# A change to a kernel

A Trainium2 kernel in Tile. Each change is traced through the code before it is run; then its result is given, and at the end why.

## The inputs

From the reference program:

~~~python
D_MODEL = 2048
BATCH = 1
SEQ = 256
DEPTH = 1
DEC_BATCH = 8
DEC_SEQ = 8
PAST_LEN = 2048
PAGE_SIZE = 128
W_A = D_MODEL // 4
N_HEADS_A = 4
CONV_K = 31
W_B = D_MODEL // 4
N_HEADS_B = 4
HEAD_B = W_B // N_HEADS_B
CHUNK = 128
W_C = D_MODEL // 2
SSM_GROUP = 16
N_GROUPS_C = W_C // SSM_GROUP
SSM_STATE = 64
W_MIX = W_A + W_B + W_C
D_IN = 2 * W_A + 2 * W_B + W_C
D_FF = -(-(8 * D_MODEL) // (3 * 256)) * 256
EPS = 1e-6
LOG_DT_MIN = -6.907755
LOG_DT_MAX = -2.302585
kernel_name = "hymba_conv_gmlp_s5_decode_step"
_first_inputs = setup_inputs
_narrow_inputs = setup_inputs
~~~

The reference program's inputs, by name, type and shape:

~~~text
x_prompt: float32 [1, 256, 2048]
x_sample: float32 [8, 8, 2048]
state_conv: float32 [1, 8, 30, 512]
state_ssm_re: float32 [1, 8, 64, 64]
state_ssm_im: float32 [1, 8, 64, 64]
g_mix: float32 [1, 2048]
w_in: float32 [1, 2048, 3072]
conv_w: float32 [1, 31, 512]
conv_b: float32 [1, 512]
ln_a_g: float32 [1, 512]
ln_a_b: float32 [1, 512]
ln_v_g: float32 [1, 512]
ln_v_b: float32 [1, 512]
w_s: float32 [1, 4, 128, 128]
b_s: float32 [1, 4, 128]
a_re: float32 [1, 64, 64]
a_im: float32 [1, 64, 64]
log_dt: float32 [1, 64]
b_re: float32 [1, 64, 64, 16]
b_im: float32 [1, 64, 64, 16]
c_re: float32 [1, 64, 16, 64]
c_im: float32 [1, 64, 16, 64]
d_skip: float32 [1, 64, 16]
w_glu: float32 [1, 64, 16, 32]
b_glu: float32 [1, 64, 32]
w_out: float32 [1, 2048, 2048]
g_ffn: float32 [1, 2048]
w_gu: float32 [1, 2048, 11264]
w_down: float32 [1, 5632, 2048]
g_final: float32 [2048]
~~~

## The kernel

This version passes the check below. Parts that the changes do not touch are left out, as marked.

~~~python
import math
from contextlib import ExitStack
import concourse.bass as bass
import concourse.tile as tile
from concourse import mybir
from concourse.masks import make_identity
F32 = mybir.dt.float32
F32R = mybir.dt.float32r
I32 = mybir.dt.int32
AF = mybir.ActivationFunctionType
ALU = mybir.AluOpType
PSUM = bass.MemoryType.PSUM
NT = 320
NP = 256
KC = 16
EPS = 1e-6
MAGIC = 12582912.0
MULT, ADD, SUB = ALU.mult, ALU.add, ALU.subtract
FF_BLOCKS = [(0, 16), (16, 32), (32, 44)]
SQH = math.sqrt(0.5)
GAP = 3
ORDER = "C0 C1 C2 C3 K0 C4 C5 C6 C7 K1 A2 U0 A3 U1 K2 V K3 U2 U3".split()
ZS, ZW, Z4 = 288, 596, 592
def build(nc, tc, I, O):
    with ExitStack() as ctx:
        ctx.enter_context(tc.manual_schedule())
        _build(ctx, nc, tc, I, O)
class Vec:
    def __init__(self, v):
        self.v, self.t = v, 0.0
    def _add(self, out, fixed, per):
        n = 1
        for d in out.shape[1:]:
            n *= d
        self.t += max(fixed + per * n, 0.19)
    def tensor_tensor(self, out, a, b, op):
        self._add(out, 0.068, 0.00104)
        return self.v.tensor_tensor(out, a, b, op=op)
    def scalar_tensor_tensor(self, out, a, s, b, op0, op1):
        self._add(out, 0.129, 0.00104)
        return self.v.scalar_tensor_tensor(out, a, s, b, op0=op0, op1=op1)
    def tensor_scalar(self, out, a, s1, s2, op0, op1=None):
        self._add(out, 0.129, 0.0006)
        if op1 is None:
            return self.v.tensor_scalar(out, a, s1, s2, op0=op0)
        return self.v.tensor_scalar(out, a, s1, s2, op0=op0, op1=op1)
    def tensor_copy(self, out, a):
        self._add(out, 0.068, 0.00104)
        return self.v.tensor_copy(out, a)
    def bn_stats(self, out, a):
        self._add(a, 0.068, 0.00104)
        return self.v.bn_stats(out, a)
    def bn_aggr(self, out, a):
        self.t += 0.1
        return self.v.bn_aggr(out, a)
    def reciprocal(self, out, a):
        self._add(out, 0.068, 0.0063)
        return self.v.reciprocal(out, a)
class Later:
    def __init__(self, v):
        self.v, self.ops = v, []
    def __getattr__(self, name):
        return lambda *a, **k: self.ops.append(lambda: getattr(self.v, name)(*a, **k))
class Wait:
    def __init__(self, n):
        self.n = n
class Task:
    def __init__(self, prio, gen):
        self.prio, self.gen, self.due, self.done = prio, gen, 0, False
class Side:
    def __init__(self, vec):
        self.vec, self.live, self.now, self.pe = vec, [], 0, 0.0
    def add(self, prio, gen):
        t = Task(prio, gen)
        self.live.append(t)
        self.live.sort(key=lambda x: x.prio)
        return t
    def step(self, t):
        try:
            y = next(t.gen)
        except StopIteration:
            t.done = True
            self.live.remove(t)
            return None
        if isinstance(y, Wait):
            t.due = self.now + y.n
        return y
    def run(self):
        self.now += 1
        for t in list(self.live):
            if t.prio < 1 and t.due <= self.now and not t.done:
                self.step(t)
        skip = None
        while self.vec.t <= self.pe:
            ready = [t for t in self.live if t.due <= self.now and t.prio >= 1]
            if not ready:
                break
            t = ready[0]
            if t is skip:
                if len(ready) > 1 and ready[1].prio < GAP:
                    t = ready[1]
                else:
# ... lines 103 to 105 left out
    def until(self, cond):
        while not cond():
            self.now += 1
            for t in list(self.live):
                if t.due <= self.now and not t.done:
                    self.step(t)
    def finish(self, t):
        self.until(lambda: t.done)
def _build(ctx, nc, tc, I, O):
    A, G, T = nc.scalar, nc.gpsimd, nc.tensor
    V = Vec(nc.vector)
    side = Side(V)
    wp = ctx.enter_context(tc.tile_pool(name="w", bufs=3))
    ap4 = ctx.enter_context(tc.tile_pool(name="a4", bufs=12))
    kp = ctx.enter_context(tc.tile_pool(name="k", bufs=1))
    dp = ctx.enter_context(tc.tile_pool(name="d", bufs=2, space=bass.MemoryType.DRAM))
    pacc = ctx.enter_context(tc.tile_pool(name="pacc", bufs=3, space=PSUM))
    psm = ctx.enter_context(tc.tile_pool(name="psm", bufs=2, space=PSUM))
    psc = ctx.enter_context(tc.tile_pool(name="psc", bufs=3, space=PSUM))
    mixers = ExitStack()
    mp = mixers.enter_context(tc.tile_pool(name="mix", bufs=1))
    def acc():
        return pacc.tile([128, 512], F32, tag="acc", name="acc")
    def sm():
        return psm.tile([128, 512], F32, tag="sm", name="sm")
    def sc():
        return psc.tile([128, 512], F32, tag="sc", name="sc")
    def a4(dt, name):
        return ap4.tile([128, 4, NT], dt, tag="a4", name=name)
    def tmp(tag, shape=(128, NT), dt=F32, bufs=1):
        return mp.tile(list(shape), dt, tag=tag, name=tag, bufs=bufs)
    units = []
    S = {}
    def unit(src, n, mm, cost, pre=None, post=None, whole=False, early=None):
        units.append(dict(src=src, n=n, mm=mm, cost=cost, pre=pre, post=post, whole=whole, early=early))
    def halves(u, n):
        return (slice(0, n // 2), slice(n // 2, n)) if u < 5 else (slice(0, n),)
    def load(u):
        if u < len(units):
            d = units[u]
            d["raw"] = wp.tile([128, d["n"]], F32, tag="raw", name="raw")
            for o in halves(2 * u, d["n"]):
                nc.sync.dma_start(d["raw"][:, o], d["src"][:, o])
    def split_hi(u):
        if u < len(units):
            d = units[u]
            d["hi"] = wp.tile([128, d["n"]], F32 if d["whole"] else F32R, tag="hi", name="hi")
            for o in halves(u, d["n"]):
                A.activation(d["hi"][:, o], d["raw"][:, o], AF.Copy)
    def split_lo(u):
        if u < len(units) and not units[u]["whole"]:
            d = units[u]
            d["lo"] = wp.tile([128, d["n"]], F32R, tag="lo", name="lo", bufs=2)
            for o in halves(u, d["n"]):
                V.tensor_tensor(d["lo"][:, o], d["raw"][:, o], d["hi"][:, o].bitcast(F32), op=SUB)
    class Box:
        ps = None
    def tile_units(src, rows, post, need=None, psum=acc):
        n = src.shape[1] // 128
        box = Box()
        def make(u, m):
            def pre():
                if need is not None:
                    need()
                if u == 0:
                    box.ps = psum()
            def mm(hi, lo, a, b):
                r = rows()
                ps = box.ps[:, :NT]
                for j in range(a, b):
                    c = slice(j * 128, j * 128 + 128)
                    T.matmul(ps, hi[:, c], r[u + j][0], start=u + j == 0, stop=False)
                    T.matmul(ps, hi[:, c], r[u + j][1], start=False, stop=False)
                for j in range(a, b):
                    T.matmul(ps, lo[:, j * 128:j * 128 + 128], r[u + j][0], start=False, stop=u + j == n - 1)
# ... lines 181 to 188 left out
    def add_tile(*a, **k):
        for x in tile_units(*a, **k):
            unit(*x)
    zero = tmp("g1")[:, 0:128]
    nc.vector.memset(zero, 0.0)
    wps = psm.tile([128, 512], F32, tag="sm", name="wps")
    for _ in range(11):
        T.matmul(wps[:, 0:128], zero, zero, start=True, stop=True)
    gcols = kp.tile([128, 3, KC], F32, name="gcols")
    nc.scalar.dma_start(gcols, I["gcols"])
    epst = kp.tile([128, 1], F32, name="epst")
    nc.vector.memset(epst, EPS)
    warm = kp.tile([128, 1], F32, name="warm")
    A.activation(warm, epst, AF.Copy)
    xs = [a4(F32, "x") for _ in range(4)]
    def x_load(q, j, n):
        nc.sync.dma_start(xs[q][:, j:j + n, :], I["xT"][:, 4 * q + j:4 * q + j + n, :])
    prm = tmp("t2", (128, 256))[:, 0:96].rearrange("p (a b) -> p a b", a=3)
    nc.gpsimd.dma_start(prm, I["s5p"])
    cv = tmp("cv", (128, 4, 3))
# ... lines 209 to 213 left out
    hb = tmp("hb", (128, 4, 1))
    def samples(row):
        return row[:, ZS:ZS + 304].rearrange("p (s t) -> p s t", s=8)
    ones128 = kp.tile([128, 128], F32, name="ones128")
    G.memset(ones128, 1.0 / 128)
    ident = kp.tile([128, 128], F32, name="ident")
    make_identity(nc, ident)
    bds = []
    zrows = [dp.tile([128, ZW], F32, tag="zr", name="zr", bufs=4) for _ in range(4)]
# ... lines 223 to 228 left out
    dks = [dp.tile([128, 224], F32, tag="dk", name="dk") for _ in range(2)]
    for t in dks:
        nc.scalar.dma_start(t[:, 0:96], zero[:, 0:96])
    cent = kp.tile([128, 128], F32, name="cent")
    id32 = kp.tile([128, 32], F32, name="id32")
    def inv_sqrt(pool, var, shape, tag, neg, n=1.0):
        big = "is" if shape[1] == NT else "ic"
        r0 = pool.tile(shape, F32, tag=big + "0", name=big + "0")
        A.activation(r0, var, AF.Abs_reciprocal_sqrt, bias=epst[:, 0:1], scale=1.0 / n)
        t = pool.tile(shape, F32, tag=big + "1", name=big + "1")
# ... lines 239 to 244 left out
        r = pool.tile(shape, F32, tag=tag, name=tag) if tag else r0
        V.scalar_tensor_tensor(r, t, 1.5, r0, op0=SUB, op1=MULT)
        yield None
        return r
    E = Later(V)
    cnt = [0]
    ppb = tmp("wv", (128, 1536))
    def pt(shape=(128, 32)):
        n = 1
        for d in shape[1:]:
            n *= d
        o = cnt[0]
        cnt[0] += n
        assert cnt[0] <= 1344
        v = ppb[:, o:o + n]
        return v if len(shape) == 2 else v.rearrange("p (a b) -> p a b", a=shape[1])
    def round_(out, x):
        E.tensor_scalar(out, x, MAGIC, None, op0=ADD)
        E.tensor_scalar(out, out, MAGIC, None, op0=SUB)
    def stt(out, a, s, b, op0, op1):
        E.scalar_tensor_tensor(out, a, s, b, op0=op0, op1=op1)
# ... lines 266 to 268 left out
        E.tensor_scalar(n, xc, 1.4426950408889634, None, op0=MULT)
# ... lines 270 to 272 left out
        cs = [1.0 / math.factorial(k) for k in range(8, 0, -1)]
        E.tensor_scalar(p, r, cs[0], None, op0=MULT)
        for c in cs[1:]:
            stt(p, p, c, r, ADD, MULT)
        E.tensor_scalar(n, n, 127.0, 8388608.0, op0=ADD, op1=MULT)
# ... lines 278 to 285 left out
    E.tensor_tensor(da, dt, ar, op=MULT)
    E.tensor_tensor(th, dt, ai, op=MULT)
# ... lines 288 to 302 left out
    E.tensor_tensor(r2, rr, rr, op=MULT)
    cs = [(-1) ** (k // 2) / math.factorial(k) for k in range(15, 1, -2)]
    E.tensor_scalar(sp, r2, cs[0], None, op0=MULT)
# ... lines 306 to 309 left out
    E.tensor_scalar(hf, k5, 0.5, None, op0=MULT)
    round_(fr, hf)
    E.tensor_tensor(fr, hf, fr, op=SUB)
    E.tensor_tensor(fr, fr, fr, op=MULT)
    E.tensor_scalar(fr[:, 0, :], fr[:, 0, :], -8.0, 1.0, op0=MULT, op1=ADD)
    E.tensor_scalar(fr[:, 1, :], fr[:, 1, :], 8.0, 1.0, op0=MULT, op1=SUB)
    E.tensor_tensor(sp, sp, fr, op=MULT)
# ... lines 317 to 322 left out
    pr, kk = pt(), tmp("kk", (128, 2, 32))
    rd = tmp("oc")[:, 0:32]
    def rd_params(V):
        den, d2 = (tmp(t)[:, 0:32] for t in ("g1", "g2"))
        V.tensor_tensor(den, ar, ar, op=MULT)
        V.tensor_tensor(d2, ai, ai, op=MULT)
        V.tensor_tensor(den, den, d2, op=ADD)
        V.reciprocal(rd, den)
        V.tensor_tensor(d2, den, rd, op=MULT)
        V.tensor_scalar(d2, d2, -1.0, 2.0, op0=MULT, op1=ADD)
        V.tensor_tensor(rd, rd, d2, op=MULT)
    def k_params():
        abi = pw[:, 1, 1, :]
        E.tensor_scalar(pr, pw[:, 0, 1, :], 1.0, None, op0=SUB)
        E.tensor_tensor(u1, pr, ar, op=MULT)
        E.tensor_tensor(u2, abi, ai, op=MULT)
        E.tensor_tensor(u1, u1, u2, op=ADD)
        E.tensor_tensor(kk[:, 0, :], u1, rd, op=MULT)
        E.tensor_tensor(u1, abi, ar, op=MULT)
        E.tensor_tensor(u2, pr, ai, op=MULT)
        E.tensor_tensor(u1, u1, u2, op=SUB)
        E.tensor_tensor(kk[:, 1, :], u1, rd, op=MULT)
# ... lines 345 to 347 left out
    def cmul(o, x, y):
        n = o.stop - o.start
        v1, v2 = (v[:, 0:n] for v in (w1, w2))
        xr, xi = (pw[:, i, x:x + 1, :].to_broadcast([128, n, 32]) for i in range(2))
        E.tensor_tensor(v1, xr, pw[:, 0, y, :], op=MULT)
        E.tensor_tensor(v2, xi, pw[:, 1, y, :], op=MULT)
        E.tensor_tensor(pw[:, 0, o, :], v1, v2, op=SUB)
        E.tensor_tensor(v1, xr, pw[:, 1, y, :], op=MULT)
        E.tensor_tensor(v2, xi, pw[:, 0, y, :], op=MULT)
        E.tensor_tensor(pw[:, 1, o, :], v1, v2, op=ADD)
# ... lines 358 to 364 left out
    for n in (1, 2, 4):
        x = [apw[:, 2 - i, :, 0:n] for i in range(2)]
        y = [apw[:, 2 - i, :, n - 1:n].to_broadcast([128, 32, n]) for i in range(2)]
        v1, v2 = apu[:, 0, :, 0:n], apu[:, 1, :, 0:n]
        for i, j, op in ((0, 0, SUB), (1, 1, ADD)):
# ... lines 370 to 373 left out
    def params():
        for i, f in enumerate(E.ops[8:]):
            f()
            if i + 8 == kk_done:
                S["kk"] = True
            if i % 3 == 2:
                yield Wait(1)
                while V.t > side.pe + 1.5:
                    yield Wait(1)
        S["params"] = True
    def bc(x, n=16):
        return x.unsqueeze(len(x.shape)).to_broadcast(list(x.shape) + [n])
    xh, xl = [a4(F32R, "xh") for _ in range(4)], [a4(F32R, "xl") for _ in range(4)]
    hrows = [(xh[k // 4][:, k % 4, :], xl[k // 4][:, k % 4, :]) for k in range(KC)]
    def x_split(q, a=0, b=4):
        for j in range(a, b):
            g = gcols[:, 0, 4 * q + j:4 * q + j + 1]
            A.activation(xh[q][:, j, :], xs[q][:, j, :], AF.Copy, scale=g)
            V.scalar_tensor_tensor(xl[q][:, j, :], xs[q][:, j, :], g, xh[q][:, j, :].bitcast(F32), op0=MULT, op1=SUB)
    def norm_task():
        b, c = tmp("H", (128, 2, 4, NT)), tmp("U", (128, 2, 4, NT))
        sq = [b[:, 0], b[:, 1], c[:, 0], c[:, 1]]
        s = sq[0]
        for i in range(4):
            A.activation(sq[i], xs[i], AF.Square)
            yield Wait(1)
        V.tensor_tensor(s, s, sq[1], op=ADD)
        yield Wait(3)
        V.tensor_tensor(sq[2], sq[2], sq[3], op=ADD)
        yield Wait(3)
        V.tensor_tensor(s, s, sq[2], op=ADD)
        yield Wait(3)
        V.tensor_tensor(s[:, 0:2, :], s[:, 0:2, :], s[:, 2:4, :], op=ADD)
        yield Wait(1)
        V.tensor_tensor(s[:, 0, :], s[:, 0, :], s[:, 1, :], op=ADD)
        xs.clear()
        S["m"] = [a4(F32, "m") for _ in range(4)]
        ssq = s[:, 0, :]
        yield Wait(4)
        pv = sm()
        T.matmul(pv[:, :NT], ones128, ssq, start=True, stop=True)
        yield None
        S["rstd"] = yield from inv_sqrt(mp, pv[:, :NT], [128, NT], "rs", False, 16.0)
        pc = sm()
        for b_, o in enumerate((0, 128, 192)):
            T.matmul(pc[:, b_:b_ + 1], ssq[:, o:o + 128], ones128[:, 0:1], start=True, stop=True)
        yield Wait(2)
        S["rcol"] = yield from inv_sqrt(mp, pc[:, 0:3], [128, 3], "rc", False, 16.0)
    stage = [None] * 8
    S["of"] = 0
    def post_gate(h):
        def f(ps):
            side.until(lambda: "rstd" in S)
            gs = S["gs", h] = tmp("gs", bufs=2)
            V.tensor_tensor(gs, ps, S["rstd"], op=MULT)
            A.activation(gs, gs, AF.Tanh, scale=0.5)
        return f
    def post_val(h):
        def f(ps):
            row, gs, r = S["row", h], S["gs", h], S["rstd"]
            V.scalar_tensor_tensor(gs, gs, 1.0, ps, op0=ADD, op1=MULT)
            V.scalar_tensor_tensor(row[:, 30:286], gs[:, 0:NP], 0.5, r[:, 0:NP], op0=MULT, op1=MULT)
            V.scalar_tensor_tensor(samples(row)[:, :, 30:38], gs[:, NP:].rearrange("p (s t) -> p s t", s=8), 0.5,
                                   r[:, NP:].rearrange("p (s t) -> p s t", s=8), op0=MULT, op1=MULT)
            side.add(0.3, conv_in(h))
        return f
    def row_load(h):
        S["row", h] = tmp("row", (128, ZW), bufs=2)
        G.dma_start(S["row", h], I["rows"][h])
    def conv_in(h):
        row = zrows[h]
        yield Wait(2)
        G.dma_start(row, S["row", h])
        yield Wait(5)
        if h < 2:
            row_load(h + 2)
        while h and ("k", h - 1) not in S:
            yield Wait(1)
        z4 = S["z4", h] = tmp("z4", (128, 4, Z4))
        base = row[0:1, 0:1]
        for g in range(4):
            G.dma_start(z4[:, g], bass.AP(tensor=base.tensor, offset=base.offset + 32 * g * ZW,
                                           ap=[[1, 4], [ZW, 32], [1, Z4]]))
    def k_pre(h):
        def f():
            side.until(lambda: ("z4", h) in S)
            S["kps", h] = acc()
        return f
    def k_mm(h):
        def f(w, i):
            ps, z4 = S["kps", h], S["z4", h]
            o, n = (0, NP) if i < 3 else (NP, 64)
            taps = ((0, 1, 2), (3, 4, 5), (6, 7), range(8))[i]
            for j in taps:
                for g in range(4):
                    c = slice(32 * g, 32 * g + 32)
                    if i < 3:
                        x = z4[:, g, 4 * j:4 * j + NP]
                    else:
                        x = z4[:, g, ZS:ZS + 304].rearrange("p (s t) -> p s t", s=8)[:, :, 4 * j:4 * j + 8]
                    T.matmul(ps[c, o:o + n], w[:, 32 * (8 * g + j):32 * (8 * g + j) + 32], x,
                             start=j == 0, stop=j == 7, tile_position=(0, 32 * g))
        return f
    def k_post(h):
        def fn():
            side.until(lambda: S["of"] < 7)
            S["of"] += 1
            f = tmp("of", bufs=7)
            A.activation(f, S["kps", h][:, :NT], AF.Identity, bias=cv[:, h, 0:1])
            S["k", h] = True
            side.add(0.9, mix_a(h, f))
            if h == 3:
                b_load()
        return fn
    def mix_a(h, f):
        while h and ("tail", h - 1) not in S:
            yield Wait(1)
        yield Wait(2)
        yc = sm()
        T.matmul(yc[:, :NT], cent, f, start=True, stop=True)
        side.pe += 0.53
        side.add(3, mix_a_tail(h, yc, f))
    def mix_a_tail(h, yc, o):
        A.activation(o, yc[:, :NT], AF.Square)
        yield Wait(2)
        var = sm()
        T.matmul(var[:, :NT], ones128, o, start=True, stop=True)
        side.pe += 0.53
        yield Wait(2)
        r = yield from inv_sqrt(mp, var[:, :NT], [128, NT], None, True)
        V.tensor_tensor(r, yc[:, :NT], r, op=MULT)
        A.activation(o, r, AF.Tanh, scale=nhg[:, h, :], bias=hb[:, h, :])
        A.activation(r, r, AF.Identity, scale=nhg[:, h, :], bias=hb[:, h, :])
        yield Wait(2)
        V.scalar_tensor_tensor(o, o, 1.0, r, op0=ADD, op1=MULT)
        S["tail", h] = True
        stage[h] = o
    def a_units(h):
        ps = acc if h else sc
        return (tile_units(I["win"][8 + 2 * h], lambda: hrows, post_gate(h), psum=ps),
                tile_units(I["win"][9 + 2 * h], lambda: hrows, post_val(h), psum=ps))
    def post_cu(ct):
        def f(ps):
            side.until(lambda: "rstd" in S)
            if ct == 0:
                S["U"] = tmp("U", (128, 8, 4, 80))
            us, U = tmp("zc", (128, 4, 80), bufs=3), S["U"]
            for t, o in ((slice(0, NP), us[:, :, 0:64]), (slice(NP, NT), us[:, :, 64:80])):
                x, y = (z[:, t].rearrange("p (b r j) -> p j r b", b=8, j=4) for z in (ps, S["rstd"]))
                V.tensor_tensor(o.rearrange("p j (r b) -> p j r b", b=8), x, y, op=MULT)
            if ct % 2 == 0:
                S["du"] = dp.tile([128, 2, 4, 80], F32, tag="du", name="du")
            du = S["du"]
            side.add(0.1, u_layout(ct, us, du))
        return f
    def u_layout(ct, us, du):
        U = S["U"]
        yield Wait(2)
        nc.sync.dma_start(du[:, ct % 2], us)
        if ct % 2 == 1:
            yield Wait(5)
            for j in range(4):
                nc.sync.dma_start(U[32 * j:32 * j + 32, ct - 1:ct + 1],
                            du[:, :, j, :].rearrange("(p g) t q -> g t p q", p=4))
            S["U due", ct // 2] = side.now + 4
    def bb_task():
        while "kk" not in S:
            yield Wait(1)
        bb = S["bb"] = tmp("bb", (128, 2, 32, 16))
        w12 = tmp("H", (128, 2, 32, 16))
        w1, w2 = w12[:, 0], w12[:, 1]
        kr, ki = bc(kk[:, 0, :]), bc(kk[:, 1, :])
        for o, x, y, op in ((0, 0, 1, SUB), (1, 1, 0, ADD)):
            V.tensor_tensor(w1, kr, bld[:, x], op=MULT)
# ... lines 548 to 551 left out
            yield None
        while "params" not in S:
            yield Wait(1)
        side.add(0.6, c_states())
        side.add(0.7, c_mats())
    def powers(E, bd, ct, src, p0, step, tags):
        n, s0 = (3, 0) if step < 0 else (4, 1)
        sl = slice(p0, None if p0 + n * step < 0 else p0 + n * step, step)
        q = slice(4 * ct, 4 * ct + 4)
        def pb(ri):
            return bc(pw[:, ri, sl, q].rearrange("p s q -> p q s"))
        def xb(ri):
            return src[:, ri].unsqueeze(2).to_broadcast([128, 4, n, 16])
        for o, x, y, op in ((0, 0, 1, SUB), (1, 1, 0, ADD)):
            t_ = tags[2 * o:2 * o + 2] if len(tags) == 4 else tags
# ... lines 567 to 578 left out
    def power0(bd, src, slot):
        for g in range(2):
            s = slice(64 * g, 64 * g + 64)
            A.activation(bd[s, :, :, slot, g, :], src[s], AF.Copy)
    def cat(x):
        return x.rearrange("p j g c -> p (j g c)")
    def c_raw(ct):
        for k in (ct, ct + 1):
            if k < 8 and ("craw", k) not in S:
                S["craw", k] = tmp("craw", (128, 2, 4, 16), bufs=2)
                nc.gpsimd.dma_start(S["craw", k], I["s5c"][:, :, 4 * k:4 * k + 4, :])
        return S["craw", ct]
    def c_glu_w(ct):
        for k in (ct, ct + 1):
            if k < 8 and ("wg", k) not in S:
                S["wg", k] = tmp("wg", (128, 2, 128), bufs=2)
                G.dma_start(S["wg", k], I["wglu"][k])
        return S["wg", ct]
    def c_inputs():
        src = S["src"] = [S["bb"][:, :, 4 * ct:4 * ct + 4, :] for ct in range(8)]
        for ct in range(8):
            while ct - S["T"] >= 2:
                yield Wait(1)
            for y in powers(V, bds[ct % 2], ct, src[ct], 3, -1, ("g1", "g2")):
                if y == "place":
                    yield Wait(2)
            S["b due", ct] = side.now + 3
        S["P"] = True
    def c_states():
        H = S["H"] = tmp("H", (128, 2, 32, 88))
# ... lines 609 to 612 left out
        for i in range(9):
# ... lines 614 to 622 left out
            if ct >= 0:
                while side.now < S.get(("U due", ct // 2), 1e9):
                    yield Wait(1)
                U = S["U"]
# ... lines 627 to 636 left out
            if i < 8:
                ps = []
                for ri in range(2):
# ... lines 640 to 642 left out
                    P = tmp("P", (128, 4, 128), bufs=2)
# ... lines 644 to 651 left out
    def recurrence(k):
        h = slice(16 * k, 16 * k + 16)
        H, F = S["H"][:, :, h], S["F"][:, :, h]
        h0 = S["h0"][:, :, h]
        wv = S["scratch"]
        def step(dst, src, p, n, to=None):
            shape = [128, 2, 16, n]
            r1, r2_ = (wv[:, k, i].rearrange("p a (b c) -> p a b c", b=16)[:, :, :, 0:n] for i in range(2))
            ar, ai = apw[:, 2:3, h, p - 1:p].to_broadcast(shape), apw[:, 0:2, h, p - 1:p].to_broadcast(shape)
            V.tensor_tensor(r1, ar, src, op=MULT)
            yield None
            V.tensor_tensor(r2_, ai, src[:, ::-1], op=MULT)
            yield None
            V.tensor_tensor(r1, r1, dst if to is None else to, op=ADD)
            yield "gap"
            V.tensor_tensor(dst, r1, r2_, op=ADD)
            yield "gap"
        E = F[:, :, :, 1:9]
        row = [H[:, :, :, 8 * j:8 * j + 8] for j in range(11)]
# ... lines 671 to 692 left out
    def c_mats():
# ... lines 694 to 698 left out
        raw = {}
        def pool():
            for t in m[:3]:
                A.activation(t, ones128[:, None, 0:1].to_broadcast([128, 4, NT]), AF.Copy, scale=0.0)
                yield None
            for ct in range(8):
                r = c_raw(ct)
                while ct >= 3 and "E" not in S or ct >= 5 and S["y"] < ct - 4:
                    yield Wait(1)
                if ct == 4:
                    while ("h0", 1) not in S:
                        yield Wait(1)
                    t = tmp("wv", (128, 1536))[:, 0:1280]
# ... lines 712 to 717 left out
                for y in powers(V, bd[ct], ct, r, 1, 1, ("t1", "t2")):
                    if y == "place":
                        yield Wait(2)
                    else:
                        yield None
                S["pow due", ct] = side.now + 1
        side.add(0.69, pool())
        for ct in range(8):
            for g in range(2):
                s = slice(64 * g, 64 * g + 64)
                A.activation(bbd[s, :, :, g, :], bb[s, :, 4 * ct:4 * ct + 4, :], AF.Copy)
            while side.now < S.get(("pow due", ct), 1e9):
                yield Wait(1)
            pr_ = sc()
# ... lines 732 to 735 left out
            side.pe += 0.6
            side.add(0.4, mat_t(ct, pr_, bd[ct], two))
            yield Wait(2)
    def mat_t(ct, pr_, bd, two):
        while ct > 1 and ("kpad", ct - 2) not in S:
            yield Wait(1)
        kpad = tmp("kpad", (128, 128), bufs=2)
# ... lines 743 to 750 left out
        yield Wait(2)
        nc.sync.dma_start(dk[:, 96:224], kpad)
        S["kpad", ct] = True
        yield Wait(3)
        for j in range(4):
            nc.sync.dma_start(Tt[32 * j:32 * j + 32],
                        dk[:, (3 - j) * 32:(3 - j) * 32 + 128].rearrange("(p g) x -> g p x", p=4))
        S["mats"][ct] = bd, Tt
        S["mat due", ct] = side.now + 3
    def c_out():
        H, U = S["H"], S["U"]
        side.add(0.3, c_glu())
        for i in range(8):
            while side.now < S.get(("mat due", i), 1e9) or i - S["glu"] >= 3 or ("rec", i // 4) not in S:
                yield Wait(1)
            bd, Tt = S["mats"].pop(i)
            py = sc()
            for p in range(4):
                o = py[:, 80 * p:80 * p + 80]
                T.matmul(o, cat(bd[:, 0, p, 1:5]), H[:, 0, 4 * i + p, 0:80], start=True, stop=False)
                T.matmul(o, cat(bd[:, 1, p, 1:5]), H[:, 1, 4 * i + p, 0:80], start=False, stop=False)
                T.matmul(o, Tt[:, p, :], U[:, i, p, :], start=False, stop=True)
            side.pe += 1.65
            S["y"] = i + 1
            z = tmp("z", (128, 4, 80))
            py = py[:, :NT].rearrange("p (a q) -> p a q", a=4)
            for c in (slice(0, 64), slice(64, 80)):
                A.activation(z[:, :, c].rearrange("p a (b r) -> p a r b", b=8),
                             py[:, :, c].rearrange("p a (r b) -> p a r b", b=8), AF.Gelu_apprx_tanh)
            side.add(0.2, z_layout(i, z))
            yield Wait(2)
    def z_layout(i, z):
        zc = S["zc", i] = tmp("zc", (128, 4, 80), bufs=3)
        dz = dp.tile([128, 4, 80], F32, tag="dz", name="dz")
        yield Wait(2)
        nc.sync.dma_start(dz, z)
        yield Wait(4)
        for p in range(4):
            nc.sync.dma_start(zc[32 * p:32 * p + 32], dz[:, p, :].rearrange("(j g) q -> g j q", j=4))
        S["z due", i] = side.now + 3
    def c_glu():
        crows, half = [], {}
        c_glu_w(0)
        rest = None
        for ct in range(8):
            while side.now < S.get(("z due", ct), 1e9):
                yield Wait(1)
                if rest:
                    rest = rest()
            zf = S["zc", ct].rearrange("p a b -> p (a b)")
            wg = c_glu_w(ct)
            pa, pg = sc(), sc()
            T.matmul(pg[:, :NT], wg[:, 1], zf, start=True, stop=True)
            T.matmul(pa[:, :NT], wg[:, 0], zf, start=True, stop=True)
            del S["zc", ct]
            S["glu"] = ct + 1
            side.pe += 1.07
            t1, t2 = tmp("g1"), tmp("g2")
            A.activation(t2, pg[:, :NT], AF.Tanh, scale=0.5, bias=hbgl[:, ct, 1:2])
            A.activation(t1, pa[:, :NT], AF.Identity, scale=0.5, bias=hbgl[:, ct, 0:1])
            if rest:
                rest = rest()
            yield Wait(2)
            o = tmp("oc")
            V.scalar_tensor_tensor(o.rearrange("p (q j) -> p j q", j=4), t2.rearrange("p (j q) -> p j q", j=4), 1.0,
                                   t1.rearrange("p (j q) -> p j q", j=4), op0=ADD, op1=MULT)
            if ct in (0, 4):
                while S["y"] < (4 if ct == 0 else 7):
                    yield Wait(1)
                half = (a4(F32R, "oh"), a4(F32R, "ol")) if ct else [tmp(f"bd{k}", (128, 4, NT), F32R) for k in range(2)]
            h, l = half[0][:, ct % 4, :], half[1][:, ct % 4, :]
            A.activation(h, o, AF.Copy)
            def rest(ct=ct, o=o, h=h, l=l):
                V.tensor_tensor(l, o, h.bitcast(F32), op=SUB)
            crows.append((h, l))
            yield Wait(2)
        rest()
        S["crows"] = crows
    def b_load():
        t = tmp("z4", (128, 2, 4, 192))
        bs, wst = S["bs"], S["wst"] = t[:, 0], t[:, 1]
        G.dma_start(bs, I["bs"].partition_broadcast(128))
        G.dma_start(wst, I["wst"])
        side.add(0.8, b_mask())
    def b_mask():
        wst = S["wst"]
        for h in range(4):
            for a, b in ((0, 128), (128, 192)):
                w = wst[:, h, a:b]
                G.affine_select(w, w, pattern=[[1, b - a]], base=a and 64, channel_multiplier=-1,
                                compare_op=ALU.is_ge, fill=0.0)
                yield Wait(1)
        S["masked"] = True
    def v_pre(u):
        def f():
            if u == 0:
                S["pv"] = [acc() for _ in range(3)]
        return f
    def v_early(u):
        def f():
            pk = S["pk", u] = tmp("gs", (128, NT), F32R, bufs=2)[:, 0:256].rearrange("p (a b) -> p a b", a=2)
            q, k = u // 2, 2 * (u % 2)
            for o, x in ((0, xl), (64, xh)):
                A.activation(pk[:, :, o:o + 64], x[q][:, k:k + 2, NP:], AF.Copy)
        return f
    def v_mm(u):
        def f(hi, lo, a, b):
            for j in range(a // 4, b // 4):
                k = 2 * u + j
                rh, rl = hrows[k]
                c = slice(512 * j, 512 * j + 512)
                for p, o in zip(S["pv"], (0, 128)):
                    T.matmul(p, rh[:, o:o + 128], hi[:, c], start=k == 0, stop=False)
                    T.matmul(p, rl[:, o:o + 128], hi[:, c], start=False, stop=False)
                    T.matmul(p, rh[:, o:o + 128], lo[:, c], start=False, stop=k == 15)
                T.matmul(S["pv"][2], S["pk", u][:, j], hi[:, c], start=k == 0, stop=False)
                T.matmul(S["pv"][2], S["pk", u][:, j], lo[:, c], start=False, stop=k == 15)
        return f
    def v_post():
        side.until(lambda: S["y"] >= 5)
        vt = S["vt"] = tmp("wv", (128, 3, 512))
        p2 = S["pv"][2]
        V.tensor_scalar(vt[:, 0], S["pv"][0], S["rcol"][:, 0:1], None, op0=MULT)
        A.activation(vt[:, 1], S["pv"][1], AF.Copy, scale=S["rcol"][:, 1:2])
        A.activation(vt[0:64, 2], p2[0:64], AF.Copy)
        A.activation(vt[64:128, 2], p2[0:64], AF.Copy)
        V.tensor_tensor(vt[64:128, 2], p2[64:128], vt[64:128, 2], op=ADD)
        A.activation(vt[64:128, 2], vt[64:128, 2], AF.Copy, scale=S["rcol"][64:128, 2:3])
        S["b"] = side.add(2.5, b_task())
    def b_task():
        yield Wait(2)
# ... lines 882 to 919 left out
    def post_u(h):
        def f(ps):
            if h == 3:
                need_x()
            side.until(lambda: S["of"] < 7)
            S["of"] += 1
            o = S["u", h] = tmp("of", bufs=7)
            V.tensor_tensor(o, ps, S["rstd"], op=MULT)
        return f
    X = {}
    def need_c():
        side.until(lambda: "crows" in S)
        need_x()
    def need_x():
        if "xa" not in X:
            X["xa"] = [a4(F32, "xa") for _ in range(4)]
            X["row"] = [X["xa"][k // 4][:, k % 4, :] for k in range(KC)]
            for q in range(4):
                nc.sync.dma_start(X["xa"][q], I["xT"][:, 4 * q:4 * q + 4, :])
            side.add(6, split_ab())
    def split_ab():
        rows = X["ab"] = [None] * 8
# ... lines 942 to 957 left out
    def post_oc(m):
        def f(ps):
            V.tensor_tensor(X["row"][m], ps, X["row"][m], op=ADD)
        return f
    later = {}
    def after(n, f):
        later.setdefault(S["unit"] + n, []).append(f)
    Q = {}
    def need_ab():
        if "hh" not in Q:
            side.until(lambda: not side.live)
            mixers.close()
            fp = Q["fp"] = ctx.enter_context(tc.tile_pool(name="ffn", bufs=1))
            Q["hh"] = [fp.tile([128, 4, NT], F32R, tag=f"hh{i}", name=f"hh{i}") for i in range(4)]
            Q["hl"] = [fp.tile([128, 4, NT], F32R, tag=f"hl{i}", name=f"hl{i}") for i in range(4)]
            Q["rows"] = [(Q["hh"][k // 4][:, k % 4, :], Q["hl"][k // 4][:, k % 4, :]) for k in range(KC)]
            Q["ss"] = [fp.tile([128, NT], F32, name="ss2"), fp.tile([128, NT], F32, name="ss3")]
    def post_oab(m):
        def f(ps):
            x, fp = X["row"][m], Q["fp"]
            g = gcols[:, 1, m:m + 1]
            h, l = Q["rows"][m]
            q = fp.tile([128, NT], F32, tag="sq", name="sq", bufs=3)
            s = Q["ss"][0]
            V.tensor_tensor(x, ps, x, op=ADD)
            A.activation(h, x, AF.Copy, scale=g)
            A.activation(q, x, AF.Square)
            def rest():
                V.scalar_tensor_tensor(l, x, g, h.bitcast(F32), op0=MULT, op1=SUB)
                if m == 0:
                    G.tensor_copy(s, q)
                else:
                    (V if m == 15 else G).tensor_tensor(s, s, q, op=ADD)
                if m == 15:
                    after(1, total)
            def total():
                Q["pv"] = sm()
                T.matmul(Q["pv"][:, :NT], ones128, s, start=True, stop=True)
            after(1, rest)
        return f
    def rstd2(neg=False):
        if "rstd" not in Q:
            g = inv_sqrt(Q["fp"], Q["pv"][:, :NT], [128, NT], "rs2", neg, 16.0)
            while "rstd" not in Q:
                try:
                    next(g)
                except StopIteration as e:
                    Q["rstd"] = e.value
        return Q["rstd"]
    frows = {}
    def post_g(f):
        def gate(ps):
            gs = Q["g", f] = Q["fp"].tile([128, NT], F32, tag="fg", name="fg", bufs=2)
            V.tensor_tensor(gs, ps, rstd2(), op=MULT)
            A.activation(gs, gs, AF.Silu)
        def fn(ps):
            if f == 0:
                after(1, lambda: gate(ps))
            else:
                gate(ps)
        return fn
    def post_up(f):
        def fn(ps):
            fp = Q["fp"]
            if f % 4 == 0:
                if (f // 4) % 2:
                    Q["cur"] = a4(F32R, "fh"), a4(F32R, "fl")
                else:
                    Q["cur"] = (fp.tile([128, 4, NT], F32R, tag="fh", name="fh", bufs=4),
                                fp.tile([128, 4, NT], F32R, tag="fl", name="fl", bufs=4))
            ub = fp.tile([128, NT], F32, tag="fu", name="fu", bufs=2)
# ... lines 1029 to 1035 left out
    def post_d(b, m):
        def fn(ps):
# ... lines 1038 to 1041 left out
            q = Q["fp"].tile([128, NT], F32, tag="sq", name="sq", bufs=3)
# ... lines 1043 to 1049 left out
            else:
                Q["pv"] = sm()
                T.matmul(Q["pv"][:, :NT], ones128, s, start=True, stop=False)
                T.matmul(Q["pv"][:, :NT], ones128, q, start=False, stop=True)
        return fn
    def a_tiles(h):
        for t in a_units(h):
            for x in t:
                unit(*x)
    for part in zip(*a_units(0), *a_units(1)):
        for x in part:
            unit(*x)
    for t in ORDER:
        if t[0] == "A":
            a_tiles(int(t[1]))
        elif t[0] == "K":
            h = int(t[1])
            unit(I["cwd"][h], 1024, k_mm(h), 5.1, k_pre(h), k_post(h), whole=True)
        elif t[0] == "C":
            add_tile(I["win"][int(t[1])], lambda: hrows, post_cu(int(t[1])))
# ... lines 1070 to 1078 left out
    def gate_up(b):
        for f in range(*FF_BLOCKS[b]):
            add_tile(I["wgu"][f], lambda: Q["rows"], post_g(f))
            add_tile(I["wgu"][44 + f], lambda: Q["rows"], post_up(f))
    def down(b):
        f0, f1 = FF_BLOCKS[b]
        for m in range(16):
            add_tile(I["wdn"][m][:, f0 * 128:f1 * 128], lambda: [frows[f] for f in range(f0, f1)], post_d(b, m))
# ... lines 1087 to 1108 left out
    V.t = 0.0
    for u, d in enumerate(units):
# ... lines 1111 to 1113 left out
        S["unit"] = u
        if u >= 10 or "rstd" in S:
            for f in posts:
                f()
# ... lines 1118 to 1126 left out
        if u == 0:
            V.tensor_tensor(cent, ident, ones128, op=SUB)
            for p in range(4):
                s = slice(32 * p, 32 * p + 32)
                A.activation(id32[s, :], ident[s, s], AF.Copy)
            A.activation(gcols[:, 2], gcols[:, 2], AF.Copy, scale=-1.0)
        if u == 1:
            for t, n in ((cv, "cv"), (bgl, "bgl"), (dsk, "dsk")):
                nc.sync.dma_start(t, I[n])
        if u == 4:
            A.activation(hbgl, bgl, AF.Copy, scale=0.5)
            A.activation(nhg, cv[:, :, 1:2], AF.Copy, scale=-0.5)
            A.activation(hb, cv[:, :, 2:3], AF.Copy, scale=0.5)
        if u == 3:
            side.add(0.9, norm_task())
        if u in (100, 102, 104, 106):
            h = (u - 100) // 2
            nc.sync.dma_start(O["rows"][h], zrows[h])
        if u == 2:
            nc.sync.dma_start(bld, I["s5b"])
            row_load(0)
            row_load(1)
        if u == 0:
            side.add(0.5, params())
        if u == 6:
            c_raw(0)
        if u == 9:
            side.add(0.65, bb_task())
        if d["pre"]:
            d["pre"]()
        n = d["n"] // 128
        for i in range(4):
            if d["whole"]:
                d["mm"](d["hi"], i)
            else:
                d["mm"](d["hi"], d["lo"], n * i // 4, n * i // 4 + n // 4)
            side.pe += d["cost"] / 4
            side.run()
            if i == 1 and u + 1 < len(units) and units[u + 1]["early"]:
                units[u + 1]["early"]()
        for k in ("raw", "hi", "lo", "mm", "pre", "post"):
            d[k] = None
    del Q["rstd"]
    for f in posts:
        f()
    r = rstd2(True)
    def rows(q, a, b):
        return X["xa"][q][:, a:b, :]
    for E, q, a, b in ((G, 3, 0, 2), (G, 3, 2, 4), (V, 0, 0, 1), (V, 0, 1, 4), (V, 1, 0, 4), (V, 2, 0, 3), (V, 2, 3, 4)):
        E.tensor_tensor(rows(q, a, b), rows(q, a, b), r[:, None, :].to_broadcast([128, b - a, NT]), op=MULT)
    for E, q, a, b in ((nc.sync, 0, 0, 1), (nc.scalar, 0, 1, 4), (nc.sync, 3, 0, 2), (nc.scalar, 1, 0, 4),
                       (nc.sync, 3, 2, 4), (nc.scalar, 2, 0, 3), (nc.sync, 2, 3, 4)):
        E.dma_start(O["yT"][:, 4 * q + a:4 * q + b, :], rows(q, a, b))
_OUT = {
    "yT": (128, 16, 320), "rows": (4, 128, ZW), "nss": (128, 2, 32, 9), "ncv": (64, 512),
}
def layout(i):
    import numpy as np
    f = {k: np.asarray(v) for k, v in i.items()}
    def tiles(w):
        k, m = w.shape
        return np.ascontiguousarray(w.reshape(k // 128, 128, m // 128, 128).transpose(2, 1, 0, 3)).reshape(m // 128, 128, k)
    a = {}
    x = np.concatenate([f["x_prompt"].reshape(256, 2048), f["x_sample"].reshape(64, 2048)], 0)
    a["xT"] = x.T.reshape(16, 128, 320).transpose(1, 0, 2)
    a["gcols"] = np.stack([f["g_mix"][0], f["g_ffn"][0], f["g_final"]]).reshape(3, 16, 128).transpose(2, 0, 1)
    w = f["w_in"][0]
    t = tiles(w)
    order = list(range(16, 24)) + [x_ for h in range(4) for x_ in (4 + h, h)] + list(range(8, 12))
    a["win"] = t[order]
    a["wv"] = w[:, 1536:2048].reshape(8, 2, 128, 512).transpose(0, 2, 1, 3).reshape(8, 128, 1024)
    a["wout"] = tiles(f["w_out"][0])
    a["wgu"] = tiles(f["w_gu"][0])
    a["wdn"] = tiles(f["w_down"][0])
    cw = np.zeros((32, 512), np.float32)
    cw[:31] = f["conv_w"][0]
    cwd = np.zeros((4, 4, 32, 4, 8, 32), np.float32)
    for c in range(32):
        cwd[:, :, c, :, :, c] = cw.reshape(8, 4, 4, 4, 32)[..., c].transpose(2, 1, 3, 0)
    a["cwd"] = cwd.reshape(4, 128, 1024)
    a["cv"] = np.stack([f["conv_b"][0], f["ln_a_g"][0], f["ln_a_b"][0]]).reshape(3, 4, 128).transpose(2, 1, 0)
    rows = a["rows"] = np.zeros((4, 128, ZW), np.float32)
    rows[:, :, ZS:ZS + 304].reshape(4, 128, 8, 38)[..., 0:30] = f["state_conv"][0].reshape(8, 30, 4, 128).transpose(2, 3, 0, 1)
    a["lnv"] = np.stack([f["ln_v_g"][0], f["ln_v_b"][0]])
    bs = f["b_s"][0]
    a["bs"] = np.concatenate([bs, np.tile(bs[:, :8], (1, 8))], 1)
    ws = f["w_s"][0]
    wst = np.zeros((128, 4, 192), np.float32)
    wst[:, :, 0:128] = ws.transpose(2, 0, 1)
    for s in range(8):
        wst[64 + 8 * s:72 + 8 * s, :, 128 + 8 * s:136 + 8 * s] = ws[:, :8, :8].transpose(2, 0, 1)
    a["wst"] = wst
    def pairs(z):
        z = z.reshape((32, 2, 64) + z.shape[2:])
        return np.moveaxis(z, 0, 2).reshape((128, 32) + z.shape[3:])
    ld = np.broadcast_to(f["log_dt"][0][:, None], (64, 64))
    a["s5p"] = np.stack([pairs(ld), pairs(f["a_re"][0]), pairs(f["a_im"][0])], 1)
    a["s5b"] = np.stack([pairs(f["b_re"][0]), pairs(f["b_im"][0])], 1)
    a["s5c"] = np.stack([pairs(f["c_re"][0].transpose(0, 2, 1)), pairs(f["c_im"][0].transpose(0, 2, 1))], 1)
    a["h0"] = np.stack([pairs(f["state_ssm_re"][0].transpose(1, 2, 0)), pairs(f["state_ssm_im"][0].transpose(1, 2, 0))], 1)
    a["dsk"] = f["d_skip"][0].reshape(8, 128).T
    a["bgl"] = f["b_glu"][0].reshape(8, 8, 2, 16).transpose(1, 3, 0, 2).reshape(128, 8, 2)
    wg = f["w_glu"][0].reshape(8, 8, 16, 2, 16)
    wb = np.zeros((8, 8, 16, 2, 8, 16), np.float32)
    for g in range(8):
        wb[:, g, :, :, g, :] = wg[:, g]
    a["wglu"] = wb.reshape(8, 128, 2, 128)
    return {k: np.ascontiguousarray(v) for k, v in a.items()}
def unlayout(r):
    import numpy as np
    y = r["yT"].transpose(2, 1, 0).reshape(320, 2048)
    ncp = r["rows"][:, :, 256:286].transpose(2, 0, 1).reshape(1, 1, 30, 512)
    ncs = r["rows"][:, :, ZS:ZS + 304].reshape(4, 128, 8, 38)[..., 8:].transpose(2, 3, 0, 1).reshape(1, 8, 30, 512)
    s = r["nss"].reshape(2, 64, 2, 32, 9).transpose(2, 4, 3, 0, 1).reshape(2, 9, 64, 64)
    out = (y[:256].reshape(1, 256, 2048), y[256:].reshape(8, 8, 2048), ncp,
           s[0, 0].reshape(1, 1, 64, 64), s[1, 0].reshape(1, 1, 64, 64), ncs,
           s[0, 1:].reshape(1, 8, 64, 64), s[1, 1:].reshape(1, 8, 64, 64), r["ncv"].reshape(1, 8, 8, 512))
    return tuple(np.ascontiguousarray(o) for o in out)
def kernel(**inputs):
    import concourse.bacc as bacc
    from concourse.bass_utils import run_bass_kernel_spmd
    nc = bacc.Bacc("TRN2", target_bir_lowering=False, num_devices=1)
    arrays = layout(inputs)
    I = {k: nc.dram_tensor(f"in_{k}", v.shape, F32, kind="ExternalInput").ap() for k, v in arrays.items()}
    O = {k: nc.dram_tensor(f"out_{k}", s, F32, kind="ExternalOutput").ap() for k, s in _OUT.items()}
    with tile.TileContext(nc) as tc:
        build(nc, tc, I, O)
    r = run_bass_kernel_spmd(nc, [{f"in_{k}": v for k, v in arrays.items()}], core_ids=[0])
    return unlayout({k: r.results[0][f"out_{k}"] for k in _OUT})
~~~

## The check

Each version is built for the chip and then run in the instruction-level simulator with its race detector on. The run must end, and the outputs must be finite and agree with the reference within bounds. A version can fail by a data race, a semaphore race, a deadlock, NaN or inf, wrong values, a read of memory that it has not written, or a refusal by the build. The simulator fills memory that was never written with NaN and refuses most reads of bytes that still belong to an earlier tile. Tile gives a tile its slot at its first write; tiles of one tag take their slots in the order in which the code first writes them, while other ready work may be reordered; a deadlock over slots is found when the kernel is built.

## Change 1, to the kernel above

~~~diff
--- before.py
+++ after.py
@@ -19,7 +19,7 @@
 FF_BLOCKS = [(0, 16), (16, 32), (32, 44)]
 SQH = math.sqrt(0.5)
 GAP = 3
-ORDER = "C0 C1 C2 C3 K0 C4 C5 C6 C7 K1 A2 U0 A3 U1 K2 V K3 U2 U3".split()
+ORDER = "C0 C1 C2 C3 K0 C4 C5 C6 C7 K1 A2 A3 U0 U1 V U2 U3".split()
 ZS, ZW, Z4 = 288, 596, 592
 def build(nc, tc, I, O):
     with ExitStack() as ctx:
@@ -435,7 +435,10 @@
             V.scalar_tensor_tensor(row[:, 30:286], gs[:, 0:NP], 0.5, r[:, 0:NP], op0=MULT, op1=MULT)
             V.scalar_tensor_tensor(samples(row)[:, :, 30:38], gs[:, NP:].rearrange("p (s t) -> p s t", s=8), 0.5,
                                    r[:, NP:].rearrange("p (s t) -> p s t", s=8), op0=MULT, op1=MULT)
-            side.add(0.3, conv_in(h))
+            if h < 2:
+                side.add(0.3, conv_in(h))
+            else:
+                side.add(3.2 + 0.1 * h, conv_v(h))
         return f
     def row_load(h):
         S["row", h] = tmp("row", (128, ZW), bufs=2)
@@ -445,8 +448,10 @@
         yield Wait(2)
         G.dma_start(row, S["row", h])
         yield Wait(5)
-        if h < 2:
-            row_load(h + 2)
+        row_load(h + 2)
+        if h == 0:
+            cw = S["cw"] = tmp("kk", (128, 64))
+            G.dma_start(cw, I["cw"])
         while h and ("k", h - 1) not in S:
             yield Wait(1)
         z4 = S["z4", h] = tmp("z4", (128, 4, Z4))
@@ -454,6 +459,24 @@
         for g in range(4):
             G.dma_start(z4[:, g], bass.AP(tensor=base.tensor, offset=base.offset + 32 * g * ZW,
                                            ap=[[1, 4], [ZW, 32], [1, Z4]]))
+    def conv_v(h):
+        row, cw = S["row", h], S["cw"]
+        G.dma_start(O["rows"][h], row)
+        while h > 2 and ("k", h - 1) not in S or S["of"] >= 7:
+            yield Wait(1)
+        S["of"] += 1
+        f = tmp("of", bufs=7)
+        fs = f[:, NP:].rearrange("p (s t) -> p s t", s=8)
+        for k in range(31):
+            w = cw[:, 32 * (h - 2) + k:32 * (h - 2) + k + 1]
+            for o, x in ((f[:, 0:NP], row[:, k:k + NP]), (fs, samples(row)[:, :, k:k + 8])):
+                if k == 0:
+                    V.tensor_scalar(o, x, w, cv[:, h, 0:1], op0=MULT, op1=ADD)
+                else:
+                    V.scalar_tensor_tensor(o, x, w, o, op0=MULT, op1=ADD)
+            yield None
+        S["k", h] = True
+        side.add(0.9, mix_a(h, f))
     def k_pre(h):
         def f():
             side.until(lambda: ("z4", h) in S)
@@ -482,7 +505,7 @@
             A.activation(f, S["kps", h][:, :NT], AF.Identity, bias=cv[:, h, 0:1])
             S["k", h] = True
             side.add(0.9, mix_a(h, f))
-            if h == 3:
+            if h == 1:
                 b_load()
         return fn
     def mix_a(h, f):
@@ -787,7 +810,7 @@
         yield Wait(4)
         for p in range(4):
             nc.sync.dma_start(zc[32 * p:32 * p + 32], dz[:, p, :].rearrange("(j g) q -> g j q", j=4))
-        S["z due", i] = side.now + 3
+        S["z due", i] = side.now + 4
     def c_glu():
         crows, half = [], {}
         c_glu_w(0)
@@ -1139,7 +1162,7 @@
             A.activation(hb, cv[:, :, 2:3], AF.Copy, scale=0.5)
         if u == 3:
             side.add(0.9, norm_task())
-        if u in (100, 102, 104, 106):
+        if u in (100, 102):
             h = (u - 100) // 2
             nc.sync.dma_start(O["rows"][h], zrows[h])
         if u == 2:
@@ -1172,11 +1195,9 @@
     r = rstd2(True)
     def rows(q, a, b):
         return X["xa"][q][:, a:b, :]
-    for E, q, a, b in ((G, 3, 0, 2), (G, 3, 2, 4), (V, 0, 0, 1), (V, 0, 1, 4), (V, 1, 0, 4), (V, 2, 0, 3), (V, 2, 3, 4)):
-        E.tensor_tensor(rows(q, a, b), rows(q, a, b), r[:, None, :].to_broadcast([128, b - a, NT]), op=MULT)
-    for E, q, a, b in ((nc.sync, 0, 0, 1), (nc.scalar, 0, 1, 4), (nc.sync, 3, 0, 2), (nc.scalar, 1, 0, 4),
-                       (nc.sync, 3, 2, 4), (nc.scalar, 2, 0, 3), (nc.sync, 2, 3, 4)):
-        E.dma_start(O["yT"][:, 4 * q + a:4 * q + b, :], rows(q, a, b))
+    for n, (q, a, b) in enumerate(((0, 0, 1), (0, 1, 4), (1, 0, 4), (2, 0, 4), (3, 0, 3), (3, 3, 4))):
+        V.tensor_tensor(rows(q, a, b), rows(q, a, b), r[:, None, :].to_broadcast([128, b - a, NT]), op=MULT)
+        (nc.scalar if n % 2 else nc.sync).dma_start(O["yT"][:, 4 * q + a:4 * q + b, :], rows(q, a, b))
 _OUT = {
     "yT": (128, 16, 320), "rows": (4, 128, ZW), "nss": (128, 2, 32, 9), "ncv": (64, 512),
 }
@@ -1200,10 +1221,13 @@
     a["wdn"] = tiles(f["w_down"][0])
     cw = np.zeros((32, 512), np.float32)
     cw[:31] = f["conv_w"][0]
+    cs = np.zeros((2, 128, 32), np.float32)
+    cs[:, :, :31] = f["conv_w"][0][:, 256:].T.reshape(2, 128, 31)
+    a["cw"] = cs.transpose(1, 0, 2).reshape(128, 64)
     cwd = np.zeros((4, 4, 32, 4, 8, 32), np.float32)
     for c in range(32):
         cwd[:, :, c, :, :, c] = cw.reshape(8, 4, 4, 4, 32)[..., c].transpose(2, 1, 3, 0)
-    a["cwd"] = cwd.reshape(4, 128, 1024)
+    a["cwd"] = cwd.reshape(4, 128, 1024)[:2]
     a["cv"] = np.stack([f["conv_b"][0], f["ln_a_g"][0], f["ln_a_b"][0]]).reshape(3, 4, 128).transpose(2, 1, 0)
     rows = a["rows"] = np.zeros((4, 128, ZW), np.float32)
     rows[:, :, ZS:ZS + 304].reshape(4, 128, 8, 38)[..., 0:30] = f["state_conv"][0].reshape(8, 30, 4, 128).transpose(2, 3, 0, 1)
~~~

### Trace

1. The hunks, in order.
- `ORDER`: K2 and K3 are removed; the tail becomes `K1 A2 A3 U0 U1 V U2 U3`. Unit indices and the order of `acc` allocations shift.
- `post_val`: heads 2 and 3 start `conv_v(h)` at priority 3.4 and 3.5 instead of `conv_in(h)`.
- `conv_in`: `row_load(h + 2)` is unconditional; head 0 allocates `cw`, tag "kk", shape (128, 64), loaded by a GpSimd DMA from `I["cw"]`.
- `conv_v`: new; stores the SBUF "row" tile to `O["rows"][h]`, takes an "of" slot (bufs=7), runs 31 × 2 VectorE ops, sets `S["k", h]`, starts `mix_a`.
- `k_post`: `b_load()` (tag "z4") moves from h == 3 to h == 1.
- `z_layout`: "z due" is `side.now + 4`.
- Main loop: `zrows` stores only at u = 100, 102.
- Tail: six VectorE multiplies, each followed by its store.
- `layout`: adds `cw`; `cwd` is cut to 2 heads.

2. Weights. `cs[hh, p, k] = conv_w[k, 256 + 128*hh + p]`; after the transpose and reshape, column `32*hh + k`. `conv_v` reads column `32*(h-2) + k`: h = 2 gives 0..30, h = 3 gives 32..62, inside 64. The old path computes, for tap j and shift i, `row[c, 4j + i + t]` times `cw[4j + i]`; the new one `row[:, k + t]` times tap k. The sums agree, and the bias `cv[:, h, 0:1]` enters once at k = 0.

3. Ranges. Prompt: k = 30 reads `row[:, 30:286]`. Samples: k = 30 reads 30:38 of 38. `row_load` fills all 596 columns, and `post_val` overwrites 30:286 and the sample slots before `conv_v` is added. At k = 0 both `f[:, 0:256]` and `fs` are written, so all 320 columns exist before the accumulating reads. All operands are fp32 SBUF from partition 0, both pointer scalars of one dtype; legal on VectorE.

4. Tag "kk". Can `cw` get the single slot? `kk` is (128, 2, 32), 256 bytes, the same size as `cw`. `kk` is written in `params()`, started at u = 0, and read in `bb_task` (`kr, ki`), started at u = 9. A0 and A1 come first; posts are held until `u >= 10 or "rstd" in S`, and `conv_in(0)` waits 2 + 5 ticks more, so the `cw` DMA is traced after about u = 6 to 12. Is every `kk` read traced by then? `bb_task` steps once per tick once `"kk" in S`; its middle lines and the parameter op count are left out. If `cw` is traced first, the GpSimd DMA waits for the release of `kk`, that is for VectorE reads traced later. Those reads need `bld`, `kk`, and the "H" and "bb" slots; none comes from GpSimd work behind the `cw` DMA. VectorE's first need of that later GpSimd work is the conv of head 0 after K0 and the C matrices, after `bb_task`. The wait delays the queue but forms no cycle in the printed lines. If the first write of `kk` itself were traced after `cw`, `kk` would wait on `conv_v(3)`, which would be a cycle; `params()` runs three ops per tick from tick 1, which favours `kk` first. `conv_in(0)` does not test `"kk" in S`, so this rests on tick counts.

5. Tag "row", bufs=2. Rows 0 and 1 load at u = 2; `row_load(2)` and `row_load(3)` follow the copies to `zrows`, as before. Rows 2 and 3 are the last two allocations, so holding them through `conv_v` blocks nobody. The store `G.dma_start(O["rows"][h], row)` reads after `post_val`, a dependency Tile tracks; `conv_v` only reads the row. Outputs 0 and 1 come from `zrows`, 2 and 3 from SBUF: all four are written once.

6. Tag "z4", one slot. Order: z4(0), z4(1), then `b_load` in `k_post(1)`, after the K1 matmuls that read z4(1). No z4 follows, since `conv_in` runs only for h < 2. `b_mask` merely runs earlier, and `bs`, `wst` stay live until `b_task`.

7. Tag "of", seven slots. Allocations: K0, K1, conv_v(2), conv_v(3), U0..U3, eight in all, as in the passing code, so the eighth needs a decrement of `S["of"]`, which lies in lines left out (`split_ab`, `b_task`). In the old order U3 was eighth and `post_u(3)` calls `need_x()`, which starts `split_ab`, before waiting. Now a `conv_v` can be eighth. Priority 3.4 is stepped by `run` only while `self.vec.t <= self.pe` and below more urgent ready tasks, but `until` steps every due task. `v_post` calls `side.until(lambda: S["y"] >= 5)` and `post_u` calls `until`. Case a: conv_v(3) allocates before U3; then U3 is eighth as before, and its `until` loop drives conv, `mix_a` and `split_ab` forward. Case b: U3 is seventh and conv_v(3) waits on `S["of"] >= 7`; `split_ab` is already live, and stage 0 has been complete since K0. The wait `h > 2 and ("k", h - 1) not in S or S["of"] >= 7` parses as intended. Either case can progress if `split_ab` frees head 0's slot first.

8. `mix_a` ordering. `mix_a(h)` waits for `("tail", h-1)`; `conv_v(3)` waits for `("k", 2)`. The `sm` pair (yc, var) is used per head as before, but heads 2 and 3 now finish later, alongside `b_task`. Whether `b_task` holds an `sm` bank is in lines left out. `need_ab` runs `side.until(lambda: not side.live)` before `mixers.close()`, so `conv_v` and the tails are traced before the pool closes; `mix_a` adds its tail before it is removed.

9. Removed units. K2 and K3 took an `acc` and a weight slot each; their posts did `S["of"] += 1`, `S["k", h]`, `mix_a`, `b_load`, all reassigned. A3 follows A2 directly: "gs" (bufs=2) for head 2 is last read in `post_val(2)`, before `post_gate(3)`. `v_early` shares "gs" and comes after `post_val(3)`. The fixed indices 100 and 102 still lie far after `conv_in(0)` and `conv_in(1)`; most of lines 1087 to 1126 are left out and may hold further indices.

10. "z due" plus one tick delays `c_glu` slightly; `c_out` limits `i - S["glu"] >= 3`, and the "zc" slots stay bounded by it.

11. Tail. Ranges: q0 0:1 and 1:4, q1 0:4, q2 0:4, q3 0:3 and 3:4 cover all 16 rows once, each multiplied by `r` before its store. SBUF use does not grow: `cw` reuses an equal-sized slot, and `b_load`'s tile is smaller than z4.

12. Weighing. Values, shapes and coverage hold. No fault is certain. The possible ones are slot cycles: the `cw` write into the "kk" slot (step 4), then the "of" and `sm` order (steps 7, 8). The riskiest new access is the `cw` DMA; it is closed by the last `kk` read in `bb_task`, `V.tensor_tensor(w1, kr, bld[:, x], op=MULT)` and its neighbours, which need nothing queued behind that DMA. The forecast is a pass, with a deadlock at build as the main alternative.

Verdict before the run: it passes the check (chance of passing: 66 in 100).

### Result

The version deadlocked.

~~~text
DeadlockException: Deadlock detected!
Tile kk_140 (needed by I-717, InstTensorTensor from kernel.py::38) is waiting for a slot of tag 'kk' (without tag= or offset=, a tile's tag is its name) of pool 'mix' (bufs=1); all of that tag's slots are held by kk_707.
Tile raw_763 (needed by I-764, InstDMACopy from kernel.py::148) is waiting for a slot of tag 'raw' (without tag= or offset=, a tile's tag is its name) of pool 'w' (bufs=3); all of that tag's slots are held by raw_616, raw_666, raw_719.
If the tiles on a line above must be live at the same time, raise bufs= for their tag or give some of them another tag.
  line 1276, in kernel: with tile.TileContext(nc) as tc:
~~~

## Trying a fix

Step 4 names this cycle: kk_707 is `cw`, traced before I-717, the first write of kk_140, which then cannot get the tag's one slot. The load must follow the last printed `kk` read, so it moves to `bb_task`, which needs no extra space; `conv_v` must wait for it.

~~~diff
--- before.py
+++ after.py
@@ -450,7 +450,4 @@
         yield Wait(5)
         row_load(h + 2)
-        if h == 0:
-            cw = S["cw"] = tmp("kk", (128, 64))
-            G.dma_start(cw, I["cw"])
         while h and ("k", h - 1) not in S:
             yield Wait(1)
@@ -461,8 +458,9 @@
                                            ap=[[1, 4], [ZW, 32], [1, Z4]]))
     def conv_v(h):
-        row, cw = S["row", h], S["cw"]
+        row = S["row", h]
         G.dma_start(O["rows"][h], row)
-        while h > 2 and ("k", h - 1) not in S or S["of"] >= 7:
+        while "cw" not in S or h > 2 and ("k", h - 1) not in S or S["of"] >= 7:
             yield Wait(1)
+        cw = S["cw"]
         S["of"] += 1
         f = tmp("of", bufs=7)
@@ -574,4 +572,6 @@
             V.tensor_tensor(bb[:, o], w1, w2, op=op)
             yield None
+        S["cw"] = tmp("kk", (128, 64))
+        G.dma_start(S["cw"], I["cw"])
         while "params" not in S:
             yield Wait(1)
~~~

The slot now goes to `kk` first: `bb_task` waits for the flag `kk`, traces its products, and only then loads `cw`. The load waits for VectorE reads already traced, and `conv_v` runs its VectorE ops only once `S["cw"]` exists. No space is added. What remains open is a second slot cycle that this one hid, in the "of", `sm` or "a4" order of the late convolutions, or a `kk` read in left-out lines. A pass is somewhat more likely than not. Chance of passing: 66 in 100.

The patched version passed the check.

The run confirms the cause: with the `cw` load traced after the products of `bb_task`, the build ends and the outputs agree, though the patched version was not run on a chip. The patch cures the fault for the check and keeps `conv_v`; it gives up the early load of `cw`. The test of `"cw" not in S` was not tried alone, so its need is not proven. The pass also answers the forecast's doubt: no `kk` read in left-out lines stops the patched version. The try said that the load "must follow the last printed `kk` read", which is stricter than the rule: to leave the slot to `kk`, the load's write has to come after the first write of `kk`, and Tile makes it wait for the uses of `kk`. The place in `bb_task` meets both conditions, and an earlier guarded place was not tried.

## Why change 1 failed

The check's own rule decides the case: a tile gets its slot at its first write, not at the `tile()` call, and a slot of a `bufs=1` tag goes to another tile only after the last use of its holder.

Before the change `kk` was the only printed tile of its tag, so it did not matter how late `params()` first wrote it. `bb_task` tests `"kk" in S` before it reads, but `conv_in(0)` had no such test before it wrote.

On a chip. The build stops while the instructions are being ordered, so no program exists and nothing reaches a chip.

The trace in hindsight. Step 4 named the cycle and said that the order rests on tick counts, then judged it unlikely: "`params()` runs three ops per tick from tick 1, which favours `kk` first". That rate is only an upper bound. After every third op comes `while V.t > side.pe + 1.5: yield Wait(1)`, so `params()` stalls while the counted VectorE time is more than 1.5 ahead of `side.pe`. `bb_task`, started at `u == 9`, still opens with `while "kk" not in S`, which suggests that `kk` can be unwritten inside the step's window of u = 6 to 12. The exact tick needs op counts that are left out, but the order was open and unguarded.

Step 12 then closed the `cw` DMA by "the last `kk` read in `bb_task`", which holds only if `kk` already owns the slot. The "of" and `sm` cycles of steps 7 and 8 did not occur: the patched version keeps `conv_v` for heads 2 and 3 and built.

To carry over. When a new tile reuses a `bufs=1` tag, find the first write of the tile already under that tag, not its `tile()` call, and look for a line that orders the new write after it. If that write comes from a deferred, throttled task and no flag is tested, treat the order as open and follow the case where the newcomer takes the slot.
